# A change to a kernel

A Trainium2 kernel in raw Bass. Each change is traced through the code before it is run; then its result is given, and at the end why.

## The inputs

From the reference program:

~~~python
D_MODEL = 1024
BATCH = 1
SEQ = 1024
DEPTH = 2
DEC_BATCH = 1
DEC_SEQ = 32
PAST_LEN = 512
CHUNK = 64
Q_BLOCK = 128
D_HEAD = 64
H_A = (D_MODEL // 2) // D_HEAD
B_WIDTH = D_MODEL // 2
G_B = 4
B_CHUNK = 128
H_C = (D_MODEL // 2) // D_HEAD
KV_C = max(1, H_C // 4)
H_IDX = 4
D_IDX = 64
TOPK_MAX = 256
D_D = D_MODEL // 2
CONV_W = 3
D_FF = 4 * D_MODEL
N_EVEN = (DEPTH + 1) // 2
N_ODD = DEPTH // 2
EPS = 1e-6
NEG = -1e30
EVEN_SPLITS = (H_A * D_HEAD, H_A * D_HEAD, H_A * D_HEAD, B_WIDTH, B_WIDTH)
ODD_SPLITS = (H_C * D_HEAD, KV_C * D_HEAD, KV_C * D_HEAD, H_IDX * D_IDX, D_IDX, H_IDX, D_D, D_D, D_D)
EVEN_IN = sum(EVEN_SPLITS)
ODD_IN = sum(ODD_SPLITS)
MIX_OUT = H_A * D_HEAD + B_WIDTH
kernel_name = 'hybrid_streaming_encoder_step'
_drawn_inputs = setup_inputs
def setup_inputs(seed: int = 0) -> dict:
    key = jax.random.key(seed)
    ks = iter(jax.random.split(key, 32))
    def nrm(shape, scale=1.0):
        return jax.random.normal(next(ks), shape, jnp.float32) * scale
    def gain(shape):
        return 1.0 + 0.05 * nrm(shape)
    return {
        'x_prompt': nrm((BATCH, SEQ, D_MODEL)),
        'x_sample': nrm((DEC_BATCH, DEC_SEQ, D_MODEL)),
        'cache_a_k': nrm((N_EVEN, DEC_BATCH, PAST_LEN, H_A, D_HEAD)),
        'cache_a_v': nrm((N_EVEN, DEC_BATCH, PAST_LEN, H_A, D_HEAD)),
        'cache_c_k': nrm((N_ODD, DEC_BATCH, PAST_LEN, KV_C, D_HEAD)),
        'cache_c_v': nrm((N_ODD, DEC_BATCH, PAST_LEN, KV_C, D_HEAD)),
        'cache_c_kidx': nrm((N_ODD, DEC_BATCH, PAST_LEN, D_IDX)),
        'state_d_conv': nrm((N_ODD, DEC_BATCH, CONV_W - 1, D_D)),
        'norm_mix_g': gain((DEPTH, D_MODEL)),
        'norm_ffn_g': gain((DEPTH, D_MODEL)),
        'w_in_even': nrm((N_EVEN, D_MODEL, EVEN_IN), D_MODEL ** -0.5),
        'gq_a': gain((N_EVEN, D_HEAD)),
        'gk_a': gain((N_EVEN, D_HEAD)),
        'g_b': gain((N_EVEN, B_WIDTH)),
        'ws_b': nrm((N_EVEN, G_B, B_CHUNK, B_CHUNK), B_CHUNK ** -0.5),
        'bs_b': gain((N_EVEN, G_B, B_CHUNK)),
        'w_out_even': nrm((N_EVEN, MIX_OUT, D_MODEL), MIX_OUT ** -0.5),
        'w_in_odd': nrm((N_ODD, D_MODEL, ODD_IN), D_MODEL ** -0.5),
        'gq_c': gain((N_ODD, D_HEAD)),
        'gk_c': gain((N_ODD, D_HEAD)),
        'conv_w_d': nrm((N_ODD, CONV_W, D_D), CONV_W ** -0.5),
        'w_out_odd': nrm((N_ODD, MIX_OUT, D_MODEL), MIX_OUT ** -0.5),
        'w_ffn1': nrm((DEPTH, D_MODEL, D_FF), D_MODEL ** -0.5),
        'w_ffn2': nrm((DEPTH, D_FF, D_MODEL), D_FF ** -0.5),
    }
def setup_inputs(seed=0):
    import zlib
    import numpy as np
    out = dict(_drawn_inputs(seed))
    spreads = {}
    factors = {'gq_a': 4.208, 'gq_c': 8.0}
    for name, (base, spread) in spreads.items():
        noise = np.random.default_rng([zlib.crc32(name.encode()), seed]).standard_normal(out[name].shape)
        drawn = base * np.exp(spread * noise) if base else spread * noise
        out[name] = __import__('jax').numpy.asarray(drawn.astype(out[name].dtype))
    for name, factor in factors.items():
        out[name] = (out[name] * factor).astype(out[name].dtype)
    return out
~~~

## The kernel

This version passes the check below. Parts that the changes do not touch are left out, as marked.

~~~python
from contextlib import ExitStack
import concourse.bass as bass
from concourse import mybir
F32 = mybir.dt.float32
F32R = mybir.dt.float32r
U32 = mybir.dt.uint32
I32 = mybir.dt.int32
ALU = mybir.AluOpType
ACT = mybir.ActivationFunctionType
P = 128
D = 1024
KT = D // P
TP, TS = 1024, 32
NT = TP + TS
NTT = 9
NCH, CH = 3, NT // 3
FF = 4096
PAST = 512
PT = PAST // P
HD = 64
# ... lines 21 to 28 left out
EQ, EK, EV, EU, EVB = 0, 4, 8, 12, 16
OQ, OK, OV, OQI, OKI, OB, OC, OH = 0, 4, 5, 6, 8, 9, 13, 17
NZ = 21
ODD_UNITS = [(768, 256), (1024, 68), (0, 256), (256, 256), (512, 256),
             (1092, 256), (1348, 256), (1604, 256), (1860, 256), (2116, 256), (2372, 256)]
U_EIN, U_EOUT, U_F0, U_OIN, U_OOUT, U_F1, U_END = 0, 10, 14, 46, 57, 61, 93
# ... lines 35 to 50 stand in the diff
SCORE0 = [0, 0, 0] + [sum(P * (b + 1) for b in range(2, n)) for n in range(3, 9)]
SC_S = sum(P * (b + 1) for b in range(2, 8))
def tok(i):
    return i * P, (P if i < 8 else TS)
def build_encoder(nc, dram):
    ctx = ExitStack()
    with ctx:
        base = (nc.sbuf_base + 31) // 32 * 32
        def at(name, offset, shape, dtype=F32):
            return nc.alloc_sbuf_tensor_at(name, shape, dtype, offset=base + offset)
        def sem(name):
            return ctx.enter_context(nc.semaphore(name))
        ZB = NT * 4
        o_z = 0
        o_h = o_z + NZ * ZB
        o_w = o_h + 2 * KT * ZB
        o_e = o_w + 6 * UN * 4
        o_f = o_e + (SC_S + PAST + TS) * 4
        Z = at("Z", o_z, [P, NZ, NT])
        xT = at("xT", o_z, [P, KT, NT])
        hid = at("hid", o_z + KT * ZB, [P, 2, 2, 2, NT], F32R)
        hnf = at("hnf", o_z + KT * ZB, [P, 2, NT])
        rbuf = at("rbuf", o_z + 16 * ZB, [P, 2, NT])
        h = at("h", o_h, [P, KT, 2, NT], F32R)
        sq = at("sq", o_h, [P, 16, NT])
        sqx = at("sqx", o_z + 10 * ZB, [P, KT, NT])
        stage = at("stage", o_w, [P, 2, UN])
        w_sp = at("w_sp", o_w + 2 * UN * 4, [P, 2, 2, UN], F32R)
        xtok = at("xtok", o_h, [P, NTT, D])
# ... lines 80 to 90 stand in the diff
        ktok = at("ktok", o_z + 16 * ZB, [P, NTT, 512])
        abuf = at("abuf", o_h + 18432, [P, 9, QC])
        abuf2 = at("abuf2", o_h + 61440, [P, 3, QC])
# ... lines 94 to 107 left out
        PS = ctx.enter_context(nc.psum_tensor("PS", [P, 8, 512], F32))
        def psz(j):
            s = 3 * (j % 2)
            return PS[:, s:s + 3, 0:CH]
        def tri3(a):
            return a.rearrange("p (c n) -> p c n", c=NCH)
        spill = nc.dram_tensor("x_spill", [P, KT * NT], F32).ap()
# ... lines 115 to 117 left out
        job_done = sem("job_done")
        set_free = [sem("set_free0"), sem("set_free1")]
        consts = sem("consts")
        vecs = sem("vecs")
        x_in = [sem(f"x_in{i}") for i in range(NTT)]
# ... lines 123 to 129 left out
        h_ready = sem("h_ready")
# ... lines 131 to 141 left out
        pool_step = sem("pool_step")
        outs = [0]
        class Chain:
            def __init__(self, eng, s):
                self.eng, self.s, self.n, self.loop = eng, s, 0, 0
            def link(self, ins):
                self.n += 1
                ins.then_inc(self.s, 1)
                self.eng.wait_ge(self.s, self.n + self.loop)
# ... lines 151 to 155 left out
        def evacuated(eng, j, dj2=0):
            eng.wait_ge(set_free[j % 2], j // 2 + 1 + dj2)
# ... lines 158 to 180 stand in the diff
                    gemm_in_unit(pe, u, j, du=du, dj2=dj2)
                    u, j = u + 1, j + 2
                pe.wait_ge(w_split, u + 1 + du)
                pe.wait_ge(hid_ready, c0 + 2 * c + 2 + dh)
                for m in range(KT):
                    gemm_tile(pe, j + m, u % 2, 2, m * P, D, P, lambda k, b: hid[:, c % 2, k, b, :], dj2)
            with pe.Fori(0, 7) as i:
                for c in range(2):
                    chunk(c, du=i * 4, dj2=i * 10, dh=i * 4)
            chunk(14)
            chunk(15, first_up=False)
        def act_ffn(act, ch, j0, c0):
            def up(c, dj2=0, dj=0, dt=0):
                j = j0 if c == 0 else j0 + 2 + 10 * (c - 1)
                for t in range(2):
                    n = c0 + 2 * c + t
                    act.wait_ge(job_done, j + t + 1 + dj)
                    if n >= 2:
                        act.wait_ge(hid_ready, n - 1 + dt)
                    act.activation(tri3(rbuf[:, t, :]), psz(j + t), ACT.Relu).then_inc(set_free[(j + t) % 2], 1)
                    act.wait_ge(s_done, n + 1 + dt)
                    act.activation(hid[:, c % 2, t, 0, :], rbuf[:, t, :], ACT.Copy).then_inc(hhi_done, 1)
            up(0)
            with act.Fori(0, 7) as i:
# ... lines 205 to 207 left out
        def dve_ffn(dve, ch, j0, c0):
            def up(c, dj2=0, dj=0, dt=0):
                j = j0 if c == 0 else j0 + 2 + 10 * (c - 1)
                for t in range(2):
                    n = c0 + 2 * c + t
                    evacuated(dve, j + t, dj2)
                    dve.tensor_tensor(rbuf[:, t, :], rbuf[:, t, :], rbuf[:, t, :], ALU.mult).then_inc(s_done, 1)
# ... lines 215 to 217 left out
            def down(c, dj2=0, dj=0):
                j = j0 + 2 + 10 * c + (2 if c < 15 else 0)
                for m in range(KT):
                    dve.wait_ge(job_done, j + m + 1 + dj)
                    dve.tensor_tensor(tri3(xT[:, m, :]), psz(j + m), tri3(xT[:, m, :]),
                                      ALU.add).then_inc(set_free[(j + m) % 2], 1)
# ... lines 224 to 231 left out
        def x_tile_ready(eng, n, m):
            if n == 0:
                eng.wait_ge(xT_ready, NTT)
# ... lines 235 to 240 left out
        def act_norm(act, n):
            for k in range(KT):
                x_tile_ready(act, n, k)
                act.activation(sq_of(n)[:, k, :], xT[:, k, :], ACT.Square).then_inc(sq_done, 1)
# ... lines 245 to 247 left out
            act.wait_ge(job_done, j + 1)
            act.activation(tri3(rstd[:, :]), psz(j), ACT.Sqrt, bias=eps[:, 0:1],
                           scale=1.0 / D).then_inc(set_free[j % 2], 1)
            for k in range(KT):
                act.wait_ge(hf_done, 8 * n + k + 1)
                act.activation(h[:, k, 0, :], hnf[:, k % 2, :], ACT.Copy).then_inc(hi_done, 1)
        def pe_norm(pe, n):
            j = NJOB[n]
            if j >= 2:
                pe.wait_ge(set_free[j % 2], j // 2)
            for k in range(KT):
                pe.wait_ge(sq_done, 8 * n + k + 1)
                for c in range(NCH):
                    mm = pe.matmul(psz(j)[:, c, :], ones[:, :], sq_of(n)[:, k, c * CH:(c + 1) * CH],
                                   start=(k == 0), stop=(k == KT - 1))
            mm.then_inc(job_done, 1)
        def dve_norm(dve, ch, n):
            evacuated(dve, NJOB[n])
            ch.link(dve.reciprocal(rstd[:, :], rstd[:, :]))
            g0 = [G_MIX, G_FFN, G_MIX + 8, G_FFN + 8][n]
            for k in range(KT):
                dve.scalar_tensor_tensor(hnf[:, k % 2, :], xT[:, k, :], gv[:, g0 + k:g0 + k + 1], rstd[:, :],
                                         ALU.mult, ALU.mult).then_inc(hf_done, 1)
                dve.wait_ge(hi_done, 8 * NBLK[n] + k + 1)
                dve.wait_ge(hf_done, 8 * n + k + 1)
                dve.tensor_tensor(h[:, k, 1, :], hnf[:, k % 2, :], h[:, k, 0, :].bitcast(F32),
                                  ALU.subtract).then_inc(h_ready, 1)
        def act_mix(act, b, slots, done, count, stored, bytes_):
            act.wait_ge(done, count)
            act.wait_ge(stored, bytes_)
            for k, s in enumerate(slots):
                act.activation(h[:, k, 0, :], Z[:, s, :], ACT.Copy).then_inc(hi_done, 1)
            act.wait_ge(h_ready, 8 * (b + 1))
            act.dma_start(xT[:, :, :].rearrange("p k n -> p (k n)"), spill).then_inc(x_back, 16)
        def dve_mix(dve, b, slots):
            for k, s in enumerate(slots):
                dve.wait_ge(hi_done, 8 * b + k + 1)
# ... lines 285 to 360 stand in the diff
                        ins = eng.activation(x[0:m, i, :], PS[0:m, n % 8, :], ACT.Copy)
                    ins.then_inc(turn_rd[par], 1)
        ws_in = sem("ws_in")
        ws_t = sem("ws_t")
        ws_rd = sem("ws_rd")
        sg_done = sem("sg_done")
# ... lines 367 to 374 stand in the diff
            pe.wait_ge(ws_rd, 2)
            for i in range(NTT):
                c0, m = tok(i)
# ... lines 378 to 380 left out
                pe.matmul(out[:, :, 0:m], ones[0:1, :], bsr[:, :].rearrange("p (g q) -> p g q", g=4)[:, :, 0:m],
                          start=True, stop=False, skip_group_check=True)
                for g in range(4):
                    mm = pe.matmul(out[:, g, 0:m], vbtok[0:m, i, g * P:(g + 1) * P], wsT[0:m, g, 0:m],
                                   start=False, stop=True, skip_group_check=True)
                mm.then_inc(sg_done, 1)
        def dve_spatial(dve, ch):
# ... lines 388 to 391 left out
            for i in range(NTT):
                c0, m = tok(i)
                dve.wait_ge(sg_done, i + 1)
                u = Z[:, EU:EU + 4, c0:c0 + m]
                dve.tensor_tensor(u, PS[:, i % 4, :].rearrange("p (g q) -> p g q", g=4)[:, :, 0:m], u,
                                  ALU.mult).then_inc(sg_rd, 1)
# ... lines 398 to 422 left out
        def pe_stick(pe):
            pe.wait_ge(sg_rd, NTT)
            for it in range(NS + 3):
# ... lines 426 to 443 left out
                if 0 <= s < NS:
# ... lines 445 to 453 left out
                    h0 = (2 * p + e) * HD
# ... lines 455 to 457 left out
        def dve_stick(dve, ch):
            for it in range(NS + 3):
# ... lines 460 to 478 left out
                if 0 <= s < NS:
# ... lines 480 to 484 left out
                    dve.scalar_tensor_tensor(wb[s % 3][:, c0:QC], PS[:, 3 + e, c0:QC], -1.0,
                                             zs[s % 4][:, c0:QC], ALU.mult, ALU.add).then_inc(a_t, 1)
                s = it - 3
                if 0 <= s < NS and last(s) and STEPS[s][3] == 1:
# ... lines 489 to 491 left out
                    dve.tensor_copy(Z[:, EQ + p, qc * QC:(qc + 1) * QC], PS[:, 5 + g % 2, :]).then_inc(a_o, 1)
        def act_stick(act, ch):
            for it in range(NS + 3):
                if it < NS:
# ... lines 496 to 499 left out
                    act.activation(x, x, ACT.Ln, bias=1.0).then_inc(a_l, 1)
# ... lines 501 to 523 left out
        def pe_sample_stick(pe):
# ... lines 525 to 531 left out
            for kt in range(5):
                bank, n = 4 + 2 * (kt % 2), (P if kt < 4 else TS)
# ... lines 534 to 559 left out
        def dve_sample_stick(dve, ch):
# ... lines 561 to 563 left out
            for kt in range(5):
# ... lines 565 to 569 left out
                if kt == 4:
                    for hh in range(NH):
                        x = sz[0:TS, kt, hh * TS:(hh + 1) * TS]
                        ins = dve.tensor_tensor(x, x, dneg[0:TS, 0:TS], ALU.add)
# ... lines 574 to 582 left out
            for kt in range(5):
                n = P if kt < 4 else TS
                dve.wait_ge(b_s, kt + 1)
                dve.scalar_tensor_tensor(sw[0:n, kt, :], PS[0:n, kt, 0:SW], -1.0, sz[0:n, kt, :],
                                         ALU.mult, ALU.add).then_inc(b_t, 1)
# ... lines 588 to 590 left out
        def act_sample_stick(act, ch):
            for kt in range(5):
# ... lines 593 to 596 left out
                act.activation(x, x, ACT.Ln, bias=1.0).then_inc(b_l, 1)
# ... lines 598 to 619 left out
        kitok = zslot("kitok", 13, [P, NTT, HD])
        kipt = zslot("kipt", 14, [P, PT, P])
        kic = zslot("kic", 15, [P, NTT, 68])
        kS = Z[:, 8, :]
# ... lines 624 to 638 left out
        def act_z_evac(act, j0, s0, n, func):
            Zf = Z[:, :, :].rearrange("p s n -> p (s n)")
            with act.Fori(0, n // 2) as i:
                for t in range(2):
                    act.wait_ge(job_done, j0 + t + 1 + i * 2)
# ... lines 644 to 651 stand in the diff
            evacuated(pe, J_OI + 2)
            for i in range(PT):
                mm = pe.transpose(PS[:, 2, i * P:(i + 1) * P], kipt[:, i, :], ident[:, :])
            mm.then_inc(i_tp, 1)
            for i in range(NTT):
                c0, m = tok(i)
                mm = pe.transpose(PS[0:m, i // 7, (i % 7) * 68:(i % 7 + 1) * 68], Z[0:68, OKI, c0:c0 + m],
                                  ident[0:68, 0:68])
# ... lines 660 to 662 left out
            for n in range(28):
# ... lines 664 to 667 left out
                key = Z[0:64, OKI, :] if hh % 2 == 0 else kiD[64:128, :]
                b0 = 2 * (n % 4)
                if bi < 6:
                    b = bi + 2
                    q = Z[r, OQI + hh // 2, b * P:(b + 1) * P]
# ... lines 673 to 675 left out
                else:
                    q = Z[r, OQI + hh // 2, TP:NT]
# ... lines 678 to 680 left out
            pe.wait_ge(i_relu, 28)
            with pe.Fori(0, 4) as i:
# ... lines 683 to 692 stand in the diff
                for t in range(3):
                    i = (n % 3) * 3 + t
                    c0, m = tok(i)
                    mm = pe.transpose(PS[0:m, n, t * P:(t + 1) * P], Z[:, s, c0:c0 + m], ident[:, :])
                mm.then_inc(c_tp, 1)
            pe.wait_ge(cp_in, 80)
            for n in range(2):
                for i in range(PT):
                    mm = pe.transpose(PS[:, 6 + n, i * P:(i + 1) * P], kptc[:, n, i, :], ident[:, :])
# ... lines 702 to 704 left out
            def turn_out(b):
# ... lines 706 to 709 left out
                for k in range(4):
                    mm = pe.transpose(PS[:, 7, k * m:(k + 1) * m], attq[0:m, k * P:(k + 1) * P], ident[0:m, 0:m])
                mm.then_inc(c_qt, 1)
            for it in range(72 + 2):
# ... lines 714 to 749 left out
                if 0 <= t < 72:
# ... lines 751 to 757 left out
                    for kt in range(n):
# ... lines 759 to 762 left out
                        else:
                            w, v = pT[0:TS, t % 2, kt * TS:(kt + 1) * TS], vtc[0:TS, 8, g * HD:(g + 1) * HD]
# ... lines 765 to 770 left out
            pe_outproj(pe, U_OOUT, J_OOUT, 4)
        def act_odd(act, ch):
            for t in range(2):
                act.wait_ge(job_done, J_OI + t + 1)
                act.activation(tri3(Z[:, OQI + t, :]), psz(J_OI + t), ACT.Copy).then_inc(set_free[(J_OI + t) % 2], 1)
            act.wait_ge(job_done, J_OI + 3)
            act.activation(tri3(Z[0:68, OKI, :]), psz(J_OI + 2)[0:68], ACT.Copy)\
               .then_inc(set_free[(J_OI + 2) % 2], 1)
            for n in range(28):
# ... lines 780 to 784 left out
                act.activation(rl[n % 2][0:m, 0:SCN[bi]], banks(2 * (n % 4), SCN[bi], m), ACT.Relu,
                               scale=HD ** -0.5).then_inc(i_relu, 1)
            act.wait_ge(i_acc, 28)
# ... lines 788 to 794 stand in the diff
                act.wait_ge(c_m, t + 1)
                act.activation(Lb[0:m, t % 3, 0:n], Lb[0:m, t % 3, 0:n], ACT.Exp, bias=st[0:m, 1, t:t + 1],
# ... lines 797 to 801 left out
        def act_pt(act, t):
# ... lines 803 to 806 left out
            if b < 8:
                n = (b + 1) * P
                act.activation(pT[:, t % 2, 0:n], banks(4, n, P), ACT.Copy).then_inc(c_pt, 1)
            else:
                act.activation(pT[0:TS, t % 2, P:P + TS], PS[0:TS, 4, P:P + TS], ACT.Copy).then_inc(act_step, 1)
                act.activation(pT[:, t % 2, 0:P], PS[:, 4, 0:P], ACT.Copy).then_inc(c_pt, 1)
        def dve_odd(dve, ch):
# ... lines 814 to 816 left out
            for i0, n, m, b in ((0, 7, P, 0), (7, 1, P, 1), (8, 1, TS, 1)):
                c = (i0 - 7 * b) * 68
                src = PS[0:m, b, c:c + n * 68].rearrange("p (i d) -> p i d", d=68)
                dve.tensor_copy(kitok[0:m, i0:i0 + n, :], src[:, :, 0:HD]).then_inc(i_rd, 1)
                dve.tensor_scalar(wi[0:m, i0:i0 + n, :], src[:, :, HD:68], 4 ** -0.5, None, ALU.mult).then_inc(i_rd, 1)
            dve.wait_ge(i_rd, 7)
            for n in range(28):
# ... lines 824 to 829 left out
                if hh == 0:
                    dve.tensor_scalar(s, x, w, None, ALU.mult).then_inc(i_acc, 1)
                else:
                    dve.wait_ge(i_acc, n)
                    dve.scalar_tensor_tensor(s, x, w, s, ALU.mult, ALU.add).then_inc(i_acc, 1)
# ... lines 835 to 849 left out
            with dve.Fori(0, 32) as i:
# ... lines 851 to 853 left out
                for bi in range(7):
# ... lines 855 to 858 left out
                    ch.link(ins)
                ch.link(dve.tensor_tensor(f(OKF), f(CNT), f(KV), ALU.is_ge))
                ch.link(dve.tensor_scalar(u(OKI_), f(OKF), -1.0, None, ALU.mult))
                ch.link(dve.tensor_tensor(u(OKI_), u(OKI_), u(BIT), ALU.bitwise_and))
                ch.link(dve.tensor_tensor(u(KEY), u(KEY), u(OKI_), ALU.bitwise_or))
                ch.link(dve.tensor_scalar(u(BIT), u(BIT), 1, None, ALU.logical_shift_right))
            ch.end(32)
            to_float(KEY)
            dve.wait_ge(job_done, J_ON)
            for bi in range(7):
# ... lines 869 to 872 left out
                ch.link(dve.tensor_scalar(gt, s, thr, 0.0, ALU.is_gt, ALU.add, accum_out=bs_[0:m, GT, bi:bi + 1]))
                ch.link(dve.tensor_tensor(bs_[0:m, GT, bi:bi + 1], bs_[0:m, KV, bi:bi + 1],
                                          bs_[0:m, GT, bi:bi + 1], ALU.subtract))
                ch.link(dve.tensor_scalar(eq, s, thr, None, ALU.is_equal))
                ch.link(dve.tensor_tensor_scan(rank, eq, eq, 0.0, ALU.add, ALU.max))
                ch.link(dve.scalar_tensor_tensor(eq, rank, bs_[0:m, GT, bi:bi + 1], eq, ALU.is_le, ALU.mult))
                ch.link(dve.tensor_tensor(gt, gt, eq, ALU.add))
                ch.link(dve.tensor_scalar(s, gt, -1.0, BIG, ALU.add, ALU.mult))
            ch.link(dve.memset(m01[:, :, :], 0.0))
# ... lines 882 to 888 stand in the diff
                i = (n % 3) * 3
                if n % 3 < 2:
# ... lines 891 to 898 left out
            prod = lambda a, b: (Z[:, OC:OC + 4, a:b], Z[:, OH:OH + 4, a:b])
            ch.link(dve.memset(cinp[:, :, 0:2], 0.0))
            a, b = prod(0, TP)
            dve.tensor_tensor(cinp[:, :, 2:2 + TP], a, b, ALU.mult).then_inc(cv_done, 1)
            a, b = prod(TP, NT)
            dve.tensor_tensor(cinp[:, :, TP + 4:NT + 4], a, b, ALU.mult).then_inc(cv_done, 1)
            dve.wait_ge(cv_done, 2)
            for k in range(4):
                x = [cinp[:, k, j:j + NT + 2] for j in range(3)]
                w = [gv[:, G_CW + 4 * j + k:G_CW + 4 * j + k + 1] for j in range(3)]
                ch.link(dve.tensor_scalar(yc[:, :], x[0], w[0], None, ALU.mult))
                for j in (1, 2):
                    ch.link(dve.scalar_tensor_tensor(yc[:, :], x[j], w[j], yc[:, :], ALU.mult, ALU.add))
                for z0, z1, y0 in ((0, TP, 0), (TP, NT, TP + 2)):
                    z = Z[:, OB + k, z0:z1]
                    ins = dve.tensor_tensor(z, z, yc[:, y0:y0 + z1 - z0], ALU.mult)
                    ch.link(ins)
            for t in range(72):
# ... lines 917 to 927 left out
                dve.tensor_scalar(st[0:m, 1, t:t + 1], st[0:m, 0, t:t + 1], -1.0, None, ALU.mult).then_inc(c_m, 1)
# ... lines 929 to 936 left out
        def dve_block_norm(dve, ch, b):
# ... lines 938 to 944 left out
            dve.tensor_tensor(attq[0:m, :].rearrange("p (h d) -> p h d", h=8),
                              PS[0:m, 6, :].rearrange("p (h d) -> p h d", h=8),
                              r.unsqueeze(2).to_broadcast([m, 8, HD]), ALU.mult).then_inc(c_q, 1)
# ... lines 948 to 953 left out
        def sp_odd(sp_, weights):
# ... lines 955 to 961 left out
            sp_.wait_ge(job_done, J_N2 + 1)
            for e in range(2):
                sp_.dma_start(kipt[:, :, 64 * e:64 * e + 64], ki).then_inc(kip_in, 16)
            evacuated(sp_, J_OI + 2)
            sp_.dma_start(kiD[64:128, :], Z[0:64, OKI, :]).then_inc(kid_in, 16)
# ... lines 967 to 976 left out
            sp_.wait_ge(job_done, J_ON)
# ... lines 978 to 982 left out
            sp_.dma_start(vptc[:, :, :], dram["cache_c_v"][0, 0].rearrange("(i p) g d -> p i (g d)", p=P)).then_inc(cp_in, 16)
            sp_.wait_ge(sel_done, 1)
# ... lines 985 to 991 stand in the diff
            for name, x in (("new_c_v", vtc), ("new_c_k", ktc)):
                sp_.dma_start(dram[name + "_prompt"][0, 0].rearrange("(i p) g d -> p i (g d)", p=P),
# ... lines 994 to 1007 left out
        block = ctx.enter_context(nc.Block())
        cols = lambda w: w.rearrange("(k p) n -> p k n", p=P)
# ... lines 1010 to 1015 stand in the diff
            for i in range(NTT):
                src = xp[i] if i < 8 else dram["x_sample"][0]
                sp_.dma_start(xtok[0:tok(i)[1], i, :], src).then_inc(x_in[i], 16)
            def weights(u, src, width=256, du=0):
                s = u % 2
                if u >= 2:
                    sp_.wait_ge(w_split, u - 1 + du)
                dst = stage_in[s][:, :, 0:width] if src.shape[1] == KT else stage_dn[s]
                sp_.dma_start(dst, src).then_inc(w_stage[s], 16)
            def in_units(u0, w, n):
                for s in range(2):
                    weights(u0 + s, w[:, :, s * 256:(s + 1) * 256])
                with sp_.Fori(1, n // 2) as i:
                    for s in range(2):
                        weights(u0 + 2 + s, w[:, :, bass.ds(i * 512 + s * 256, 256)], du=(i - 1) * 2)
            def ffn_units(u0, w1, w2):
                weights(u0, w1[:, :, 0:256])
                with sp_.Fori(0, NCHUNK - 1) as c:
                    weights(u0 + 1, w1[:, :, bass.ds(c * 256 + 256, 256)], du=c * 2)
                    weights(u0 + 2, w2[:, bass.ds(c * 2, 2), :], du=c * 2)
                weights(u0 + 31, w2[:, 30:32, :])
            in_units(U_EIN, cols(dram["w_in_even"][0]), 10)
            sp_.dma_start(wsb[:, :, :], dram["ws_b"][0].rearrange("g p q -> p g q")).then_inc(ws_in, 16)
# ... lines 1039 to 1049 stand in the diff
                              x[:, 0:8, :]).then_inc(so, 16)
                sp_.dma_start(dram[name + "_sample"][0, 0].rearrange("t h d -> t (h d)"),
                              x[0:TS, 8, :]).then_inc(so, 16)
            sp_.dma_start(dram["new_b_v_sample"][0, 0], vbtok[0:TS, 8, :]).then_inc(out_vb, 16)
# ... lines 1054 to 1059 left out
            for i in range(NTT):
                sp_.wait_ge(y_rd[i % 2], i // 2 + 1)
                out_start(sp_, yp[i] if i < 8 else dram["y_sample"][0], xtok[0:tok(i)[1], i, :])
# ... lines 1063 to 1066 left out
            sp_.wait_ge(out_c, 128)
            sp_.wait_ge(out_dma, 16 * outs[0])
        @block.gpsimd
# ... lines 1070 to 1079 stand in the diff
                               pattern=[[-1, P]], channel_multiplier=1).then_inc(consts, 1)
            pool.affine_select(out=ctri[:, :], in_=ones[:, :], compare_op=ALU.is_gt, fill=0.0, base=0,
# ... lines 1082 to 1091 stand in the diff
                        return j0 + 2 * (u - u0) + 1
                if U_OIN <= u < U_OOUT:
                    n = u - U_OIN
                    return J_OI + 2 * n + 1 if n == 0 else J_OI + 2 * n
                u0, j0 = (U_F0, J_F0) if u < U_OIN else (U_F1, J_F1)
                n = u - u0
                if n == 0:
                    return j0 + 1
                if n == 31:
                    return j0 + 159
                return j0 + 2 + 10 * ((n - 1) // 2) + (1 if n % 2 else 9)
            def split(u, du=0, ds=0, dj=0):
                s = u % 2
                pool.wait_ge(w_stage[s], 16 * (u // 2 + 1) + ds)
                if u >= 2:
                    pool.wait_ge(job_done, last_job(u - 2) + 1 + dj)
                pool.tensor_tensor(w_sp[:, s, 0, :], stage[:, s, :], ones[:, 0:1].to_broadcast([P, UN]),
                                   ALU.mult).then_inc(w_hi_done, 1)
                pool.wait_ge(w_hi_done, u + 1 + du)
                pool.tensor_tensor(w_sp[:, s, 1, :], stage[:, s, :], w_sp[:, s, 0, :].bitcast(F32),
                                   ALU.subtract).then_inc(w_split, 1)
            def split_ffn(u0):
                for n in range(3):
                    split(u0 + n)
                with pool.Fori(0, NCHUNK - 2) as i:
# ... lines 1117 to 1123 stand in the diff
                for u in (2, 3):
                    split(u, du=i * 2, ds=i * 16, dj=i * 4)
            for u in range(U_EOUT, U_F0):
                split(u)
            split_ffn(U_F0)
            for u in range(U_OIN, U_F1):
# ... lines 1130 to 1132 left out
        def _(act):
            ch = Chain(act, act_step)
            nv = 0
            loads = [(gv[:, G_MIX:G_MIX + 16], dram["norm_mix_g"].rearrange("l (k p) -> p (l k)", p=P)),
                     (gv[:, G_FFN:G_FFN + 16], dram["norm_ffn_g"].rearrange("l (k p) -> p (l k)", p=P)),
                     (gv[:, G_VB:G_VB + 4], dram["g_b"].rearrange("a (k p) -> p (a k)", p=P)),
                     (gv[:, G_CW:G_CW + 12], dram["conv_w_d"][0].rearrange("j (k p) -> p (j k)", p=P))]
            for c, name in ((G_QA, "gq_a"), (G_KA, "gk_a"), (G_QC, "gq_c"), (G_KC, "gk_c")):
                for e in range(2):
# ... lines 1142 to 1153 stand in the diff
            act_sample_stick(act, ch)
            act_mix(act, 1, [0, 1, 2, 3, 12, 13, 14, 15], att_a, 1, out_v, 32)
            act_norm(act, 1)
            act_ffn(act, ch, J_F0, 0)
# ... lines 1158 to 1161 left out
            act_ffn(act, ch, J_F1, 32)
            for i in range(1, NTT, 2):
                act.wait_ge(y_tp, i + 1)
                act.activation(xtok[0:tok(i)[1], i, :].rearrange("p (b n) -> p b n", b=2),
                               PS[0:tok(i)[1], 2 * (i % 4):2 * (i % 4) + 2, :], ACT.Copy).then_inc(y_rd[1], 1)
# ... lines 1167 to 1172 stand in the diff
                b = 2 * (i % 4)
                dve.tensor_copy(xT[:, :, c0:c0 + m], PS[:, b:b + 2, :].rearrange("p b (k n) -> p (b k) n", k=4)[:, :, 0:m])\
# ... lines 1175 to 1181 stand in the diff
            dve_stick(dve, ch)
            dve_sample_stick(dve, ch)
            dve_mix(dve, 1, [0, 1, 2, 3, 12, 13, 14, 15])
            dve_outproj(dve, J_EOUT, 1)
            dve_norm(dve, ch, 1)
            dve_ffn(dve, ch, J_F0, 0)
# ... lines 1188 to 1190 left out
            dve_ffn(dve, ch, J_F1, 32)
            for i in range(0, NTT, 2):
                dve.wait_ge(y_tp, i + 1)
                dve.tensor_copy(xtok[0:tok(i)[1], i, :].rearrange("p (b n) -> p b n", b=2),
# ... lines 1195 to 1201 stand in the diff
                if i >= 4:
                    pe.wait_ge(xT_ready, i - 3)
                for k in range(KT):
                    mm = pe.transpose(PS[:, 2 * (i % 4) + k // 4, (k % 4) * P:(k % 4) * P + m],
                                      xtok[0:m, i, k * P:(k + 1) * P], ident[0:m, 0:m])
# ... lines 1207 to 1219 stand in the diff
            pe_sample_stick(pe)
            pe.wait_ge(att_a, 1)
            pe_outproj(pe, U_EOUT, J_EOUT, 1)
            pe_norm(pe, 1)
            pe_ffn(pe, U_F0, J_F0, 2, 0)
# ... lines 1225 to 1227 left out
            pe_ffn(pe, U_F1, J_F1, 5, 32)
            for m in range(KT):
                x_tile_ready(pe, 4, m)
            for i in range(NTT):
                c0, m = tok(i)
                if i >= 4:
                    pe.wait_ge(y_rd[i % 2], (i - 4) // 2 + 1)
                for k in range(KT):
                    mm = pe.transpose(PS[0:m, 2 * (i % 4) + k // 4, (k % 4) * P:(k % 4 + 1) * P],
                                      xT[:, k, c0:c0 + m], ident[:, :])
# ... lines 1238 to 1266 left out
~~~

## The check

Each version is built for the chip and then run in the instruction-level simulator with its race detector on. The run must end, and the outputs must be finite and agree with the reference within bounds. A version can fail by a data race, a semaphore race, a deadlock, NaN or inf, wrong values, a read of memory that it has not written, or a refusal by the build. The simulator fills memory that was never written with NaN and refuses most reads of bytes that still belong to an earlier tile.

## Change 1, to the kernel above

~~~diff
--- before.py
+++ after.py
@@ -35,16 +35,16 @@
 J_N0 = 0
 J_EIN = 1
 J_EN = 21
-J_EOUT = 30
-J_N1 = 38
-J_F0 = 39
-J_N2 = 199
-J_OI = 200
-J_OIN = 203
-J_ON = 221
-J_OOUT = 226
-J_N3 = 234
-J_F1 = 235
+J_EOUT = J_EN + 11
+J_N1 = J_EOUT + 8
+J_F0 = J_N1 + 1
+J_N2 = J_F0 + 160
+J_OI = J_N2 + 1
+J_OIN = J_OI + 3
+J_ON = J_OIN + 18
+J_OOUT = J_ON + 7
+J_N3 = J_OOUT + 8
+J_F1 = J_N3 + 1
 NCHUNK = FF // 256
 TOPK = 256
 TOPK_S = (PAST + TS) // 4
@@ -80,11 +80,12 @@
         rstd = at("rstd", o_e, [P, NT])
         ident = at("ident", o_f, [P, P])
         ones = at("ones", o_f + 512, [P, P])
-        blk = at("blk", o_f + 1024, [P, P])
+        spread = at("spread", o_f + 1024, [P, P])
         gv = at("gv", o_f + 1536, [P, 64])
         eps = at("eps", o_f + 1792, [P, 1])
         wi = at("wi", o_f + 1824, [P, NTT, 4])
         bs_ = at("bs_", o_f + 1984, [P, 10, 8])
+        heads = at("heads", o_f + 2304, [P, 32])
         G_MIX, G_FFN, G_QA, G_KA, G_VB, G_QC, G_KC, G_CW = 0, 16, 32, 33, 34, 38, 39, 40
         vtok = at("vtok", o_h, [P, NTT, 512])
         vbtok = at("vbtok", o_h + 18432, [P, NTT, 512])
@@ -158,23 +159,26 @@
         def out_start(eng, dst, src, **kw):
             eng.dma_start(dst, src, **kw).then_inc(out_dma, 16)
             outs[0] += 1
-        def gemm_tile(pe, j, slot, nk, wcol, wstep, m, rhs, dj2=0):
-            pe.wait_ge(set_free[j % 2], j // 2 + dj2)
+        def gemm_tile(pe, j, slot, nk, wcol, wstep, m, rhs, dj2=0, h0=None):
+            if j >= 2:
+                pe.wait_ge(set_free[j % 2], j // 2 + dj2)
             out = psz(j)
             for k in range(nk):
+                if h0 is not None:
+                    pe.wait_ge(h_ready, h0 + k + 1)
                 for n, (a, b) in enumerate(((0, 0), (0, 1), (1, 0))):
                     lhs = w_sp[:, slot, a, k * wstep + wcol:k * wstep + wcol + m]
                     for c in range(NCH):
                         mm = pe.matmul(out[0:m, c, :], lhs, rhs(k, b)[:, c * CH:(c + 1) * CH],
                                        start=(k == 0 and n == 0), stop=(k == nk - 1 and n == 2))
             mm.then_inc(job_done, 1)
-        def gemm_in_unit(pe, u, j, widths=(P, P), du=0, dj2=0):
+        def gemm_in_unit(pe, u, j, widths=(P, P), du=0, dj2=0, h0=None):
             pe.wait_ge(w_split, u + 1 + du)
             for t, m in enumerate(widths):
-                gemm_tile(pe, j + t, u % 2, KT, t * P, 256, m, lambda k, b: h[:, k, b, :], dj2)
+                gemm_tile(pe, j + t, u % 2, KT, t * P, 256, m, lambda k, b: h[:, k, b, :], dj2,
+                          h0 if t == 0 else None)
         def pe_ffn(pe, u0, j0, blkh, c0):
-            pe.wait_ge(h_ready, 8 * (blkh + 1))
-            gemm_in_unit(pe, u0, j0)
+            gemm_in_unit(pe, u0, j0, h0=8 * blkh)
             def chunk(c, first_up=True, du=0, dj2=0, dh=0):
                 u, j = u0 + 2 * c + 1, j0 + 2 + 10 * c
                 if first_up:
@@ -285,76 +289,119 @@
                 dve.tensor_tensor(h[:, k, 1, :], Z[:, s, :], h[:, k, 0, :].bitcast(F32),
                                   ALU.subtract).then_inc(h_ready, 1)
         def pe_outproj(pe, u0, j0, b):
-            pe.wait_ge(h_ready, 8 * (b + 1))
-            with pe.Fori(0, 2) as i:
-                for s in range(2):
-                    gemm_in_unit(pe, u0 + s, j0 + 2 * s, du=i * 2, dj2=i * 2)
+            for s in range(4):
+                gemm_in_unit(pe, u0 + s, j0 + 2 * s, h0=8 * b if s == 0 else None)
         def dve_outproj(dve, j0, times):
             dve.wait_ge(x_back, 16 * times)
             for m in range(KT):
                 dve.wait_ge(job_done, j0 + m + 1)
                 dve.tensor_tensor(tri3(xT[:, m, :]), psz(j0 + m), tri3(xT[:, m, :]),
                                   ALU.add).then_inc(set_free[(j0 + m) % 2], 1)
-        E_NORMS = [(EVB, 4, ones, G_VB, 1.0 / 512)] + [(EQ + i, 1, blk, G_QA, 1.0 / HD) for i in range(4)] + \
-                  [(EK + i, 1, blk, G_KA, 1.0 / HD) for i in range(4)]
-        O_NORMS = [(OQ + i, 1, blk, G_QC, 1.0 / HD) for i in range(4)] + [(OK, 1, blk, G_KC, 1.0 / HD)]
+        E_HEADS = [(EQ, 4, G_QA), (EK, 4, G_KA)]
+        O_HEADS = [(OQ, 4, G_QC), (OK, 1, G_KC)]
         zsq = sem("zsq")
+        zr = sem("zr")
         zn = sem("zn")
-        def act_znorm(act, norms, j0, q0, jlast):
-            evacuated(act, jlast - 1)
-            evacuated(act, jlast - 2)
+        def act_znorm(act, groups, r, j0, vb=False):
+            evacuated(act, j0 - 1)
+            evacuated(act, j0 - 2)
+            slots = [s + i for s, cnt, _ in groups for i in range(cnt)] + ([EVB + i for i in range(4)] if vb else [])
+            for n, s in enumerate(slots):
+                act.activation(sq[:, n, :], Z[:, s, :], ACT.Square).then_inc(zsq, 1)
+            for i, (_, cnt, _) in enumerate(groups):
+                act.wait_ge(job_done, j0 + i + 1)
+                act.activation(tri3(sq[0:32 * cnt, r + i, :]), psz(j0 + i)[0:32 * cnt], ACT.Sqrt,
+                               bias=eps[0:32 * cnt, 0:1]).then_inc(set_free[(j0 + i) % 2], 1)
+            if vb:
+                act.wait_ge(job_done, j0 + 3)
+                act.activation(tri3(sq[:, r + 2, :]), psz(j0 + 2), ACT.Sqrt, bias=eps[:, 0:1],
+                               scale=1.0 / 512).then_inc(set_free[j0 % 2], 1)
+        def pe_zsums(pe, groups, r, j0, q0, vb=False):
             n = 0
-            for s, cnt, _, _, _ in norms:
-                for i in range(cnt):
-                    act.activation(sq[:, n, :], Z[:, s + i, :], ACT.Square).then_inc(zsq, 1)
-                    n += 1
-            n = 0
-            for i, (s, cnt, _, _, scale) in enumerate(norms):
-                act.wait_ge(job_done, j0 + i + 1)
-                act.activation(tri3(sq[:, n, :]), psz(j0 + i), ACT.Sqrt, bias=eps[:, 0:1],
-                               scale=scale).then_inc(set_free[(j0 + i) % 2], 1)
-                n += cnt
-        def pe_znorm(pe, norms, j0, q0):
-            n = 0
-            for i, (s, cnt, w, _, _) in enumerate(norms):
+            for i, (_, cnt, _) in enumerate(groups):
                 j = j0 + i
                 pe.wait_ge(set_free[j % 2], j // 2)
                 for t in range(cnt):
                     pe.wait_ge(zsq, q0 + n + 1)
                     for c in range(NCH):
-                        mm = pe.matmul(psz(j)[:, c, :], w[:, :], sq[:, n, c * CH:(c + 1) * CH],
-                                       start=(t == 0), stop=(t == cnt - 1))
+                        mm = pe.matmul(psz(j)[32 * t:32 * t + 32, c, :], heads[:, :],
+                                       sq[:, n, c * CH:(c + 1) * CH], start=True, stop=True)
                     n += 1
                 mm.then_inc(job_done, 1)
-        def dve_znorm(dve, ch, norms, j0):
-            n = 0
-            for i, (s, cnt, _, g, _) in enumerate(norms):
+            if vb:
+                j = j0 + 2
+                pe.wait_ge(set_free[j % 2], j // 2)
+                for t in range(4):
+                    pe.wait_ge(zsq, q0 + n + 1)
+                    for c in range(NCH):
+                        mm = pe.matmul(psz(j)[:, c, :], ones[:, :], sq[:, n, c * CH:(c + 1) * CH],
+                                       start=(t == 0), stop=(t == 3))
+                    n += 1
+                mm.then_inc(job_done, 1)
+        def pe_zspread(pe, groups, r, j, r0):
+            for i, (_, cnt, _) in enumerate(groups):
+                pe.wait_ge(zr, r0 + i + 1)
+                for t in range(cnt):
+                    pe.wait_ge(set_free[j % 2], j // 2)
+                    for c in range(NCH):
+                        mm = pe.matmul(psz(j)[:, c, :], spread[32 * t:32 * t + 32, :],
+                                       sq[32 * t:32 * t + 32, r + i, c * CH:(c + 1) * CH], start=True, stop=True)
+                    mm.then_inc(job_done, 1)
+                    j += 1
+        def dve_znorm(dve, ch, groups, r, j0, vb=False):
+            for i, (_, cnt, _) in enumerate(groups):
                 evacuated(dve, j0 + i)
-                ch.link(dve.reciprocal(sq[:, n, :], sq[:, n, :]))
+                dve.reciprocal(sq[0:32 * cnt, r + i, :], sq[0:32 * cnt, r + i, :]).then_inc(zr, 1)
+            j = j0 + len(groups)
+            if vb:
+                evacuated(dve, j)
+                ch.link(dve.reciprocal(sq[:, r + 2, :], sq[:, r + 2, :]))
+                for t in range(4):
+                    dve.scalar_tensor_tensor(Z[:, EVB + t, :], Z[:, EVB + t, :], gv[:, G_VB + t:G_VB + t + 1],
+                                             sq[:, r + 2, :], ALU.mult, ALU.mult).then_inc(zn, 1)
+                j += 1
+            for s, cnt, g in groups:
                 for t in range(cnt):
-                    gc = g + (t if cnt > 1 else 0)
-                    dve.scalar_tensor_tensor(Z[:, s + t, :], Z[:, s + t, :], gv[:, gc:gc + 1], sq[:, n, :],
-                                             ALU.mult, ALU.mult).then_inc(zn, 1)
-                n += cnt
+                    dve.wait_ge(job_done, j + 1)
+                    dve.scalar_tensor_tensor(tri3(Z[:, s + t, :]), tri3(Z[:, s + t, :]), gv[:, g:g + 1], psz(j),
+                                             ALU.mult, ALU.mult).then_inc(set_free[j % 2], 1)
+                    j += 1
+        v_turned, v_read = sem("v_turned"), sem("v_read")
         turned = sem("turned")
         turn_rd = [sem("turn_dve"), sem("turn_act")]
-        E_TURNS = [(s, x, i) for s, x in ((EVB, vbtok), (EV, vtok), (EK, ktok)) for i in range(NTT)]
+        E_TURNS = [(s, x, i) for s, x in ((EVB, vbtok), (EK, ktok)) for i in range(NTT)]
+        def pe_turn(pe, bank, s, i):
+            c0, m = tok(i)
+            for t in range(4):
+                mm = pe.transpose(PS[0:m, bank, t * P:(t + 1) * P], Z[:, s + t, c0:c0 + m], ident[:, :])
+            return mm
+        def pe_v_turns(pe):
+            for i in range(NTT):
+                if i >= 2:
+                    pe.wait_ge(v_read, i - 1)
+                pe_turn(pe, 6 + i % 2, EV, i).then_inc(v_turned, 1)
+        def act_v_turns(act):
+            act.wait_ge(job_done, J_EN + 3)
+            for i in range(NTT):
+                _, m = tok(i)
+                act.wait_ge(v_turned, i + 1)
+                act.activation(vtok[0:m, i, :], PS[0:m, 6 + i % 2, :], ACT.Copy).then_inc(v_read, 1)
         def pe_even_turns(pe):
-            pe.wait_ge(zn, 12)
+            evacuated(pe, J_EOUT - 1)
+            evacuated(pe, J_EOUT - 2)
+            pe.wait_ge(zn, 4)
+            pe.wait_ge(v_read, NTT)
             for n, (s, x, i) in enumerate(E_TURNS):
-                c0, m = tok(i)
                 if n >= 8:
                     pe.wait_ge(turn_rd[n % 2], (n - 8) // 2 + 1)
-                for t in range(4):
-                    mm = pe.transpose(PS[0:m, n % 8, t * P:(t + 1) * P], Z[:, s + t, c0:c0 + m], ident[:, :])
-                mm.then_inc(turned, 1)
+                pe_turn(pe, n % 8, s, i).then_inc(turned, 1)
         def read_even_turns(eng, par):
             for n, (s, x, i) in enumerate(E_TURNS):
                 if n % 2 == par:
                     _, m = tok(i)
                     eng.wait_ge(turned, n + 1)
                     if x is ktok:
-                        eng.wait_ge(turned, 18)
+                        eng.wait_ge(turned, NTT)
                     if par == 0:
                         ins = eng.tensor_copy(x[0:m, i, :], PS[0:m, n % 8, :])
                     else:
@@ -367,8 +414,8 @@
         sg_rd = sem("sg_rd")
         def pe_spatial(pe):
             pe.wait_ge(ws_in, 32)
-            pe.wait_ge(turn_rd[0], 14)
-            pe.wait_ge(turn_rd[1], 13)
+            pe.wait_ge(turn_rd[0], NTT)
+            pe.wait_ge(turn_rd[1], NTT)
             for g in range(4):
                 mm = pe.transpose(PS[:, 7, g * P:(g + 1) * P], wsb[:, g, :], ident[:, :])
             mm.then_inc(ws_t, 1)
@@ -644,8 +691,7 @@
                     dst = Zf[:, bass.ds(i * (2 * NT) + (s0 + t) * NT, NT)]
                     act.activation(tri3(dst), psz(j0 + t), func).then_inc(set_free[(j0 + t) % 2], 1)
         def pe_odd(pe):
-            pe.wait_ge(h_ready, 32)
-            gemm_in_unit(pe, U_OIN, J_OI)
+            gemm_in_unit(pe, U_OIN, J_OI, h0=24)
             gemm_in_unit(pe, U_OIN + 1, J_OI + 2, widths=(68,))
             pe.wait_ge(kip_in, 32)
             evacuated(pe, J_OI + 1)
@@ -683,10 +729,10 @@
                 for s in range(2):
                     gemm_in_unit(pe, U_OIN + 2 + s, J_OIN + 2 * s, du=i * 2, dj2=i * 2)
             gemm_in_unit(pe, U_OIN + 10, J_OIN + 16)
-            pe_znorm(pe, O_NORMS, J_ON, 12)
+            pe_zsums(pe, O_HEADS, 5, J_ON, 12)
+            pe_zspread(pe, O_HEADS, 5, J_ON + 2, 2)
             evacuated(pe, J_OOUT - 1)
             evacuated(pe, J_OOUT - 2)
-            pe.wait_ge(zn, 17)
             pe.wait_ge(sel_done, 1)
             for n in range(6):
                 s = OV if n < 3 else OK
@@ -788,7 +834,7 @@
             act.wait_ge(ki_out, 32)
             act_z_evac(act, J_OIN, OQ, 6, ACT.Copy)
             act_z_evac(act, J_OIN + 6, OB, 12, ACT.Copy)
-            act_znorm(act, O_NORMS, J_ON, 12, J_ON)
+            act_znorm(act, O_HEADS, 5, J_ON)
             for t in range(72):
                 b, hh = t // 8, t % 8
                 m, n = (P, (b + 1) * P) if b < 8 else (TS, PAST + TS)
@@ -882,7 +928,7 @@
             ch.link(dve.memset(m01[0:64, 0, 64:128], NEG))
             dve.memset(m01[0:64, 1, 192:256], NEG).then_inc(sel_done, 1)
             dve.wait_ge(sel_done, 1)
-            dve_znorm(dve, ch, O_NORMS, J_ON)
+            dve_znorm(dve, ch, O_HEADS, 5, J_ON)
             for n in range(6):
                 x = vtc if n < 3 else ktc
                 dve.wait_ge(c_tp, n + 1)
@@ -985,7 +1031,8 @@
             for j in range(2):
                 sp_.dma_start(cinp[:, :, TP + 2 + j], dram["state_d_conv"][0, 0, j].rearrange("(k p) -> p k", p=P),
                               allow_slow_non_contiguous=True).then_inc(cst_in, 16)
-            sp_.wait_ge(zn, 17)
+            evacuated(sp_, J_OOUT - 1)
+            evacuated(sp_, J_OOUT - 2)
             sp_.dma_start(kS[64:128, :], Z[0:64, OK, :]).then_inc(ks_in, 16)
             sp_.dma_start(kS[0:64, :], Z[64:128, OK, :]).then_inc(ks_in, 16)
             sp_.wait_ge(c_rd[0], 8)
@@ -1010,6 +1057,7 @@
         rows = lambda w: w.rearrange("(r p) n -> p r n", p=P)
         stage_in = [stage[:, s, :].rearrange("p (k n) -> p k n", k=KT) for s in range(2)]
         stage_dn = [stage[:, s, :].rearrange("p (k n) -> p k n", k=2) for s in range(2)]
+        CONSTS = 5
         @block.sync
         def _(sp_):
             xp = dram["x_prompt"][0].rearrange("(i p) d -> i p d", p=P)
@@ -1039,11 +1087,13 @@
             sp_.dma_start(bsr[:, :], dram["bs_b"].rearrange("a g p -> a (g p)")).then_inc(ws_in, 16)
             weights(U_EOUT, cols(dram["w_out_even"][0])[:, :, 0:256])
             weights(U_EOUT + 1, cols(dram["w_out_even"][0])[:, :, 256:512])
-            sp_.wait_ge(zn, 12)
+            sp_.wait_ge(zn, 4)
+            evacuated(sp_, J_EOUT - 1)
+            evacuated(sp_, J_EOUT - 2)
             sp_.dma_start(kpt[:, :, :], dram["cache_a_k"][0, 0].rearrange("(i p) h d -> p i (h d)", p=P)).then_inc(b_in, 16)
             sp_.dma_start(vpt[:, :, :], dram["cache_a_v"][0, 0].rearrange("(i p) h d -> p i (h d)", p=P)).then_inc(b_in, 16)
-            sp_.wait_ge(turn_rd[0], 14)
-            sp_.wait_ge(turn_rd[1], 13)
+            sp_.wait_ge(turn_rd[0], NTT)
+            sp_.wait_ge(turn_rd[1], NTT)
             for name, x in (("new_a_v", vtok), ("new_a_k", ktok)):
                 so = out_k if x is ktok else out_v
                 sp_.dma_start(dram[name + "_prompt"][0, 0].rearrange("(i p) h d -> p i (h d)", p=P),
@@ -1070,10 +1120,9 @@
         def _(pool):
             pool.memset(ident[:, :], 0.0).then_inc(pool_step, 1)
             pool.memset(ones[:, :], 1.0).then_inc(pool_step, 1)
-            pool.memset(blk[:, :], 0.0).then_inc(pool_step, 1)
             pool.memset(dneg[:, :], NEG).then_inc(pool_step, 1)
             pool.memset(eps[:, :], EPS).then_inc(consts, 1)
-            pool.wait_ge(pool_step, 4)
+            pool.wait_ge(pool_step, 3)
             pool.affine_select(out=ident[:, :], in_=ident[:, :], compare_op=ALU.not_equal, fill=1.0, base=0,
                                pattern=[[-1, P]], channel_multiplier=1).then_inc(consts, 1)
             pool.affine_select(out=tri[:, :], in_=ones[:, :], compare_op=ALU.is_ge, fill=0.0, base=0,
@@ -1082,10 +1131,6 @@
                                pattern=[[1, P]], channel_multiplier=-1).then_inc(consts, 1)
             pool.affine_select(out=dneg[:, :], in_=dneg[:, :], compare_op=ALU.is_ge, fill=0.0, base=0,
                                pattern=[[-1, P]], channel_multiplier=1).then_inc(consts, 1)
-            pool.wait_ge(consts, 5)
-            pool.memset(blk[0:64, 0:64], 1.0).then_inc(consts, 1)
-            pool.wait_ge(consts, 6)
-            pool.memset(blk[64:128, 64:128], 1.0).then_inc(consts, 1)
             def last_job(u):
                 for u0, j0, n in ((U_EIN, J_EIN, 10), (U_EOUT, J_EOUT, 4), (U_OOUT, J_OOUT, 4)):
                     if u0 <= u < u0 + n:
@@ -1117,7 +1162,7 @@
                     for n in (3, 4):
                         split(u0 + n, du=i * 2, ds=i * 16, dj=i * 10)
                 split(u0 + 31)
-            pool.wait_ge(consts, 7)
+            pool.wait_ge(consts, CONSTS)
             split(0)
             split(1)
             with pool.Fori(0, 4) as i:
@@ -1142,12 +1187,13 @@
                     loads.append((gv[64 * e:64 * e + 64, c:c + 1], dram[name].rearrange("a d -> d a")))
             for dst, src in loads:
                 act.dma_start(dst, src, allow_slow_non_contiguous=True).then_inc(vecs, 16)
-            act.wait_ge(consts, 7)
+            act.wait_ge(consts, CONSTS)
             act_norm(act, 0)
             act.wait_ge(spilled, 16)
             act_z_evac(act, J_EIN, EQ, 12, ACT.Copy)
             act_z_evac(act, J_EIN + 12, EU, 8, ACT.Gelu_apprx_tanh)
-            act_znorm(act, E_NORMS, J_EN, 0, J_EN)
+            act_znorm(act, E_HEADS, 12, J_EN, vb=True)
+            act_v_turns(act)
             read_even_turns(act, 1)
             act.preload_act_table_set("natural_log_exp_and_others")
             act_stick(act, ch)
@@ -1167,6 +1213,14 @@
         @block.vector
         def _(dve):
             ch = Chain(dve, dve_step)
+            ch.link(dve.memset(heads[:, :], 0.0))
+            ch.link(dve.memset(spread[:, :], 0.0))
+            ch.link(dve.memset(heads[0:64, 0:1], 1.0 / HD))
+            ch.link(dve.memset(heads[64:128, 1:2], 1.0 / HD))
+            for r in range(0, P, 32):
+                ch.link(dve.memset(spread[r:r + 2, 64:128], 1.0))
+                ch.link(dve.memset(spread[r:r + 1, 64:128], 0.0))
+                ch.link(dve.memset(spread[r:r + 1, 0:64], 1.0))
             for i in range(NTT):
                 c0, m = tok(i)
                 dve.wait_ge(x_tp, i + 1)
@@ -1175,7 +1229,7 @@
                    .then_inc(xT_ready, 1)
             dve.wait_ge(vecs, 16 * 12)
             dve_norm(dve, ch, 0)
-            dve_znorm(dve, ch, E_NORMS, J_EN)
+            dve_znorm(dve, ch, E_HEADS, 12, J_EN, vb=True)
             read_even_turns(dve, 0)
             dve_spatial(dve, ch)
             dve.wait_ge(out_vb, 16)
@@ -1195,7 +1249,7 @@
                                 PS[0:tok(i)[1], 2 * (i % 4):2 * (i % 4) + 2, :]).then_inc(y_rd[0], 1)
         @block.tensor
         def _(pe):
-            pe.wait_ge(consts, 7)
+            pe.wait_ge(consts, CONSTS)
             for i in range(NTT):
                 c0, m = tok(i)
                 pe.wait_ge(x_in[i], 16)
@@ -1207,13 +1261,14 @@
                 mm.then_inc(x_tp, 1)
             pe.wait_ge(xT_ready, NTT)
             pe_norm(pe, 0)
-            pe.wait_ge(h_ready, 8)
-            with pe.Fori(0, 5) as i:
+            for s in range(2):
+                gemm_in_unit(pe, U_EIN + s, J_EIN + 2 * s, h0=0 if s == 0 else None)
+            with pe.Fori(0, 4) as i:
                 for s in range(2):
-                    gemm_in_unit(pe, U_EIN + s, J_EIN + 2 * s, du=i * 2, dj2=i * 2)
-            pe_znorm(pe, E_NORMS, J_EN, 0)
-            evacuated(pe, J_EOUT - 1)
-            evacuated(pe, J_EOUT - 2)
+                    gemm_in_unit(pe, U_EIN + 2 + s, J_EIN + 4 + 2 * s, du=i * 2, dj2=i * 2)
+            pe_zsums(pe, E_HEADS, 12, J_EN, 0, vb=True)
+            pe_v_turns(pe)
+            pe_zspread(pe, E_HEADS, 12, J_EN + 3, 0)
             pe_even_turns(pe)
             pe_spatial(pe)
             pe_stick(pe)
~~~

### Trace

1. Hunks in order.
- Job constants become sums.
- `blk` becomes `spread`; `heads` is added at `o_f + 2304`.
- `gemm_tile` gets `if j >= 2` and per-k `h_ready` waits through `h0`; `pe_ffn` passes it.
- `pe_outproj` is unrolled.
- The head norms become `act_znorm`, `pe_zsums`, `pe_zspread`, `dve_znorm` with new semaphore `zr`. V turns move to banks 6 and 7 with `v_turned`, `v_read`. `E_TURNS` shrinks to 18.
- `pe_spatial` and the sync stores wait for `NTT` on each `turn_rd`.
- `pe_odd`, `act_odd`, `dve_odd` use `O_HEADS`; `sp_odd` gets evacuation waits in place of `zn` 17, and `pe_odd` keeps its own without it.
- Pool drops `blk`, so `CONSTS = 5`. DVE builds `heads` and `spread`. The input projection peels two units.

2. Job numbers. `J_EN` = 21: sums 21, 22, V-branch sum 23, spreads 24 to 31, so `J_EOUT` = 32. Then `J_N1` 40, `J_F0` 41, `J_N2` 201, `J_OI` 202, `J_OIN` 205, `J_ON` 223. The odd norms use 223, 224 and spreads 225 to 229, so `J_OOUT` = 230, `J_N3` 238, `J_F1` 239. Parities of all later starts match the old ones (39 to 41, 235 to 239). The contents of `NJOB` are not printed.

3. Constants. Increments to `consts`: eps, ident, tri, ctri, dneg, which is 5. `pool_step` receives ident, ones, dneg, which is 3. Both thresholds match.

4. Who writes `heads` and `spread`? DVE, each memset linked, before its first `xT_ready`. PE waits `xT_ready, NTT` before `pe_norm`, long before `pe_zsums`. In `spread`, row r ends as ones in 0:64 and zeros in 64:128; row r+1 is zeros then ones; the other rows stay 0. Memset starts are 0, 32, 64, 96. `heads` has 1/64 in column 0 for the lower half and in column 1 for the upper.

5. Space. `bs_` ends at 1984 + 320 = 2304, so `heads` abuts it and ends at 2432. With 2048-element units: 88704 + 67584 + 49152 + 19072 = 224512, plus 2432 = 226944, against 229376 active bytes. That leaves 2432 for the base, whose value is not printed. Neighbours in the omitted allocations are unseen too.

6. Are the packed matmuls legal? `psz(j)[32 * t:32 * t + 32, c, :]` has M = 32 and starts at 0, 32, 64, 96. The Trainium skill's TensorE page permits column tiles and row tiles at those starts. Its PSUM page says `first_mm` clears bits per bank and quadrant, so `start=True` for t = 1 does not disturb t = 0. All four quadrants are written before the 128-row read; for OK only 0:32 is read. In `pe_zspread`, different row tiles must not write one bank together: t = 0 and t = 1 use different bank sets, and t = 2 waits `set_free[j % 2]` at `j // 2`, after DVE has read t = 0.

7. Values. Rows 0 and 1 hold head means; Sqrt adds eps. Rows 2 to 31 are 0, giving sqrt(1e-6) and reciprocal 1000, multiplied by zero rows of `spread`. No infinity arises. The gain column is `g` for every slot, as the old `cnt` of 1 gave.

8. Even-phase counters. Job 21 waits `set_free[1]` ≥ 10, job 22 `set_free[0]` ≥ 11, job 23 `set_free[1]` ≥ 11 (ACT frees 21). The V-branch evacuation increments `set_free[j0 % 2]`, parity 1, right for 23. Job 24 waits 12 on parity 0, job 25 waits 12 on parity 1, last job 31 waits 15. DVE frees each. `zsq` is 8 head squares then 4, in the same order on both engines. `zr` is 1, 2, then 3, 4 with `r0` = 2. Can PE and ACT block each other? ACT finishes squares and three Sqrts before `act_v_turns`; PE issues all three sums before `pe_v_turns`. No cycle appears.

9. V turns. PE reads EV; its waits for jobs 21 and 22 cover evacuations through 20. Banks 6 and 7 are outside both job sets (0 to 5). Turn 2 waits `v_read` 1, turn 8 waits 7. `vtok` covers 18432 bytes, square slots 0 to 4; ACT waits `job_done` 24, after every square was read. The spread data lies in slots 12 and 13, at 50688 onward. No overlap with it.

10. Even turns. PE waits `set_free` 16 and 16, `zn` 4, `v_read` 9, then may use banks 0 to 7. Of 18 turns each reader has nine; n = 8 waits 1 on `turn_rd[0]`, n = 17 waits 5 on `turn_rd[1]`. `ktok` overlays slots 16 to 20, hence EVB; `turned` ≥ 9 closes all EVB transposes. The sync store of `vtok` gets its order through `v_read`, then `turned`, then `turn_rd[1]`.

11. Does early gemm start expose anything? Tile 0 waits `h_ready` `h0 + k + 1` for all eight k before `job_done`. So Z or hid overwrites still come after every `hnf` and `xT` read by DVE. For `pe_outproj`, `h_ready` 8b+1 means DVE, via `hi_done` also ACT, is already past its PSUM reads of attention; the later mix steps touch only SBUF. Indices: 8b for b = 1 and 4, 16 and 40 for FFN, 24 for odd. The peeled input units give jobs 1 to 4; the loop starts at 5 and ends at 20.

12. Odd phase. Squares are slots 0 to 4, roots in slots 5 and 6 (bytes 21120 to 29568 of `h`), previously untouched by this norm. Could the selection scratch, `cinp`, `kptc`, `vptc` or `m01` lie there while ACT writes? DVE starts selection after `job_done, J_ON` and ACT's Sqrt is not ordered against it. The placements are in omitted lines, so no fault is shown; this remains open. The removed `zn` 17 waits are covered on PE and sync by evacuations of 229 and 228.

13. DVE's final product reads Z from SBUF and `psz(j)` from PSUM, a single PSUM tensor input, and signals `set_free` on that same instruction. Its start partitions are all 0.

14. Weighing: no printed line yields a fault. The riskiest new access is the row-tiled spread into a reused bank set, closed by `pe.wait_ge(set_free[j % 2], j // 2)`. The residual risks are slots 5 and 6 in the odd phase, a data race if occupied, and the unseen neighbour of `heads`. A pass is forecast.

Verdict before the run: it passes the check (chance of passing: 71 in 100).

### Result

The version passed the check.

## Why change 1 passed

A near version failed with a data race:

~~~text
RaceCondition: Serialization hazard (Pool instruction with Q7 core 4 writing SBUF partitions 64-79 then Pool instruction with Q7 core 0 writing SBUF partitions 64-79): the earlier instruction is Pool instruction #15 and engine Pool is only synchronized with Pool instructions through #9 when the current instruction issues; two Q7 cores both reading, or both writing, the same 16 SBUF partitions at the same time can corrupt data and hang the Pool engine (seen on trn2 hardware). Make the Pool engine wait for the earlier instruction's completion before it issues the current one.
Earlier instruction:
[cut]
~~~

From that version to this one (the hunks that bear on the fault; 2 others are left out):

~~~diff
--- before.py
+++ after.py
@@ -1134,12 +1132,4 @@
             pool.affine_select(out=dneg[:, :], in_=dneg[:, :], compare_op=ALU.is_ge, fill=0.0, base=0,
                                pattern=[[-1, P]], channel_multiplier=1).then_inc(consts, 1)
-            pool.memset(heads[0:64, 0:1], 1.0 / HD).then_inc(consts, 1)
-            pool.memset(heads[64:128, 1:2], 1.0 / HD).then_inc(consts, 1)
-            for a in range(4):
-                r = 32 * a
-                pool.memset(spread[r:r + 2, 64:128], 1.0).then_inc(pool_step, 1)
-                pool.memset(spread[r:r + 1, 0:64], 1.0).then_inc(consts, 1)
-                pool.wait_ge(pool_step, 6 + a)
-                pool.memset(spread[r:r + 1, 64:128], 0.0).then_inc(consts, 1)
             def last_job(u):
                 for u0, j0, n in ((U_EIN, J_EIN, 10), (U_EOUT, J_EOUT, 4), (U_OOUT, J_OOUT, 4)):
@@ -1224,4 +1214,12 @@
         def _(dve):
             ch = Chain(dve, dve_step)
+            ch.link(dve.memset(heads[:, :], 0.0))
+            ch.link(dve.memset(spread[:, :], 0.0))
+            ch.link(dve.memset(heads[0:64, 0:1], 1.0 / HD))
+            ch.link(dve.memset(heads[64:128, 1:2], 1.0 / HD))
+            for r in range(0, P, 32):
+                ch.link(dve.memset(spread[r:r + 2, 64:128], 1.0))
+                ch.link(dve.memset(spread[r:r + 1, 64:128], 0.0))
+                ch.link(dve.memset(spread[r:r + 1, 0:64], 1.0))
             for i in range(NTT):
                 c0, m = tok(i)
~~~

The easy place to break was the building of the two constant tables. The near version wrote them on Pool, with `pool.memset(heads[64:128, 1:2], 1.0 / HD)` issued after full-height `affine_select` instructions and no wait in between. Cores are counted from the operand's start partition. Core 4 of a start-0 instruction and core 0 of a start-64 one therefore both write partitions 64-79, which is what the message reports. The pair is likely the `dneg` select and this memset, since the message does not name it. The rule comes from the message; the Trainium skill's GPSIMD page adds that consecutive Pool instructions are no barrier between cores.

In the passing version every printed Pool compute operand starts at partition 0, so a core always meets its own partitions. The tables are written on DVE, each step closed by `ch.link(...)`, such as `ch.link(dve.memset(heads[64:128, 1:2], 1.0 / HD))`. They precede DVE's first `xT_ready` increment, and `pe.wait_ge(xT_ready, NTT)` orders PE's reads after them.

The kernel before the change had the same kind of start-64 write, `pool.memset(blk[64:128, 64:128], 1.0)`. There `pool.wait_ge(consts, 5)` protected it, since it waits for all four selects. `pool.wait_ge(consts, 6)` only added a wait for the write to partitions 0-63. The change removes both waits together with the writes that followed them.

The trace in hindsight. The forecast was right. Step 4 covers the deciding lines: the linked DVE memsets and `xT_ready, NTT`. It treats them as a question of who writes before the first read and of what `heads` and `spread` end up holding. Steps 3 and 4 never ask about Pool start partitions or the removed waits on `consts` 5 and 6, so the real risk was not closed by name. Step 14 ranks the row-tiled spread as riskiest, a sound check but not where the near version broke.



Steps 5 and 12 rested on left-out placements. The pass settles both for this simulator run: the build found space, and no race on root slots 5 and 6 was reported. Chip behaviour is not run.

To carry over. When constant building on Pool is added, moved or loses waits, list each instruction's start partition: a start-64 write after a start-0 write that reaches partition 64 or beyond needs a completion wait, even on different buffers.
